# A change to a kernel

A Trainium2 kernel in raw Bass. Each change is traced through the code before it is run; then its result is given, and at the end why.

## The inputs

From the reference program:

~~~python
D_MODEL = 1024
BATCH = 1
SEQ = 512
DEPTH = 2
CHUNK = 64
HEAD_DIM = 64
CONV_WIDTH = 4
ROPE_THETA = 10000.0
EPS = 1e-6
N_BRANCH = 4
LRU_WIDTH = D_MODEL
LRU_BLOCKS = D_MODEL // HEAD_DIM
LRU_BLOCK = LRU_WIDTH // LRU_BLOCKS
LRU_C = 8.0
SSD_WIDTH = D_MODEL
SSD_HEAD_DIM = 64
SSD_HEADS = SSD_WIDTH // SSD_HEAD_DIM
SSD_GROUPS = 2
SSD_STATE = 128
SSD_CONV_CH = SSD_WIDTH + 2 * SSD_GROUPS * SSD_STATE
SWA_HEADS = D_MODEL // HEAD_DIM
SWA_KV_HEADS = 4
SWA_WIDTH = SWA_HEADS * HEAD_DIM
SWA_KV_WIDTH = SWA_KV_HEADS * HEAD_DIM
WINDOW = 128
WINDOW_CHUNKS = WINDOW // CHUNK
DIFF_HEADS = D_MODEL // (2 * HEAD_DIM)
DIFF_WIDTH = DIFF_HEADS * 2 * HEAD_DIM
Q_BLOCK = 128
IN_SIZES = (LRU_WIDTH, LRU_WIDTH,
            SSD_WIDTH, SSD_CONV_CH, SSD_HEADS,
            SWA_WIDTH, SWA_KV_WIDTH, SWA_KV_WIDTH, SWA_WIDTH,
            DIFF_WIDTH, DIFF_WIDTH, DIFF_WIDTH, DIFF_WIDTH,
            N_BRANCH * D_MODEL)
D_IN = sum(IN_SIZES)
~~~

The reference program's inputs, by name, type and shape:

~~~text
x: float32 [1, 512, 1024]
pre_norm_g: float32 [2, 1024]
w_in: float32 [2, 1024, 15376]
b_merge: float32 [2, 4096]
lru_conv_w: float32 [2, 4, 1024]
lru_conv_b: float32 [2, 1024]
lru_w_r: float32 [2, 16, 64, 64]
lru_b_r: float32 [2, 1024]
lru_w_i: float32 [2, 16, 64, 64]
lru_b_i: float32 [2, 1024]
lru_lambda: float32 [2, 1024]
ssd_conv_w: float32 [2, 4, 1536]
ssd_conv_b: float32 [2, 1536]
ssd_dt_bias: float32 [2, 16]
ssd_a_log: float32 [2, 16]
ssd_d: float32 [2, 16]
ssd_norm_g: float32 [2, 1024]
swa_sinks: float32 [2, 16]
diff_lq1: float32 [2, 64]
diff_lk1: float32 [2, 64]
diff_lq2: float32 [2, 64]
diff_lk2: float32 [2, 64]
diff_norm_g: float32 [2, 128]
w_branch: float32 [2, 4, 1024, 1024]
w_out: float32 [2, 1024, 1024]
post_norm_g: float32 [2, 1024]
~~~

## The kernel

This version passes the check below. Parts that the changes do not touch are left out, as marked.

~~~python
import math
from contextlib import ExitStack
import numpy as np
import concourse.bass as bass
from concourse import mybir
F32 = mybir.dt.float32
F16 = mybir.dt.float16
BF16 = mybir.dt.bfloat16
ACT = mybir.ActivationFunctionType
ALU = mybir.AluOpType
AX = mybir.AxisListType.X
P = 128
D = 1024
S = 512
L = 2
KT = D // P
ST = S // P
HD = 64
PW = 256
# ... lines 20 to 31 left out
PANELS = []
for _j in range(4):
    PANELS += [("xa", _j, "in", C_XA + PW * _j), ("ga", _j, "in", C_GA + PW * _j)]
PANELS += [("conv", 8, "in", C_XBC + D), ("conv", 10, "in", C_XBC + D + PW),
           ("kc", 0, "in", C_KC), ("vc", 0, "in", C_VC)]
for _g in range(2):
    PANELS += [("conv", 4 * _g, "in", C_XBC + 2 * _g * PW), ("conv", 4 * _g + 2, "in", C_XBC + (2 * _g + 1) * PW),
               ("z", 2 * _g, "in", C_Z + 2 * _g * PW), ("z", 2 * _g + 1, "in", C_Z + (2 * _g + 1) * PW)]
def _merge(n):
    out = []
    for c in range(4):
        out += [("mg", 4 * n + c, "in", C_MG + n * D + PW * c), ("br", 4 * n + c, "br", PW * c)]
    return out
PANELS += _merge(0)
for _j in range(4):
    PANELS += [("qc", _j, "in", C_QC + PW * _j), ("gc", _j, "in", C_GC + PW * _j)]
PANELS += _merge(1)
for _j in range(4):
    PANELS += [("qd", _j, "in", C_QD + PW * _j), ("vd", _j, "in", C_VD + PW * _j),
               ("kd", _j, "in", C_KD + PW * _j), ("gd", _j, "in", C_GD + PW * _j)]
PANELS += _merge(2) + _merge(3)
PANELS += [("out", c, "out", PW * c) for c in range(4)]
NP = len(PANELS)
SLOT = {(k, i): p for p, (k, i, _, _) in enumerate(PANELS)}
OUT0 = SLOT[("out", 0)]
# ... lines 57 to 60 left out
VECTOR_FREES = {"xa", "conv", "ga", "z", "gc", "gd", "br", "out"}
ROTATED = ("kc", "qc", "qd", "kd")
SSD_SLOT = [16, 17, 18, 19, 21, 22, 23, 24]
SSD_END = {20: 0, 25: 1}
TURN_OF = {SLOT[("conv", _i)] + (2 if _i == 8 else 1): _i for _i in (8, 0, 2, 4, 6)}
SWA0 = SLOT[("qc", 0)] + 3
DIFF0 = SLOT[("qd", 0)] + 5
# ... lines 68 to 78 stand in the diff
        return 8, 14
    if p in SSD_SLOT:
        return 11, 14
    return 8, 12
def splits_in(p):
    if p + 1 >= OUT0:
# ... lines 85 to 90 left out
def dve_frees(tile):
    return sum(freed_by_vector(t) for t in range(tile + 1))
def transposed_before(p):
    return sum(2 for q in range(p - 1) if PANELS[q][0] == "conv" and PANELS[q][1] != 10)
def gate_writes(tile):
    return sum(PANELS[t // 2][0] in ("ga", "z", "gc", "gd", "mg") for t in range(tile))
def gate_user(n):
    t = [t for t in range(2 * NP) if PANELS[t // 2][0] in ("ga", "z", "gc", "gd", "mg")][n]
    return t + 2 if PANELS[t // 2][0] == "mg" else t
def gate_uses(tile):
    return sum(PANELS[t // 2][0] in ("ga", "z", "gc", "gd") for t in range(tile + 1))
def conv_tiles(p):
    return 2 * sum(q < p for q in CONV_SLOTS)
K_ID, K_TRI, K_ONES, K_COS, K_SIN = 0, 128, 256, 384, 896
# ... lines 105 to 109 left out
def program(nc, x, w_in, w_branch, w_out, w_r, w_i, cols_a, cols_b, rows, post_g, consts, out):
    ctx = ExitStack()
    with ctx:
# ... lines 113 to 118 left out
        X = sb("X", [P, 11264])
        Y = sb("Y", [P, 8416])
        stage = sb("stage", [P, NS, KT, PW])
        wsp = sb("wsp", [P, NB, 2, KT, PW], F16)
        G = sb("G", [P, 2, S])
        T = sb("T", [P, 1024])
        K = sb("K", [P, K_KEPT])
# ... lines 126 to 133 left out
        PS = ctx.enter_context(nc.psum_tensor("PS", [P, 8, 512], F32))
        ident, tri, ones = (K[:, a:a + P] for a in (K_ID, K_TRI, K_ONES))
# ... lines 136 to 146 left out
        CT = X[:, 1024:2048].rearrange("p (g s) -> p g s", g=2)
# ... lines 148 to 150 left out
        sE = X[:, 0:1024].rearrange("p (e g n) -> p e g n", e=2, g=4)
        sPT = X[:, 2048:3072].rearrange("p (e g n) -> p e g n", e=2, g=4)
        sy = X[:, 4096:4608].rearrange("p (e u n) -> p e u n", e=2, u=2)
# ... lines 154 to 165 left out
        vC = Y[:, 2048:3072].rearrange("p (c n) -> p c n", c=ST)
        vE = Y[:, 7168:8192].rearrange("p (c n) -> p c n", c=ST)
        qC = [Y[:, 3072 + 1024 * b:4096 + 1024 * b].bitcast(F16).rearrange("p (u c t n) -> p t u c n", u=2, c=8, t=2) for b in range(2)]
        qC_chunks = [Y[:, 3072 + 1024 * b:4096 + 1024 * b].bitcast(F16).rearrange("p (u c n) -> p u c n", u=2, c=8) for b in range(2)]
        gC = [Y[:, 5120 + 1024 * b:6144 + 1024 * b].rearrange("p (u s) -> p u s", u=2) for b in range(2)]
# ... lines 171 to 212 left out
                "eps_set", "tables_in", "first_late"]
        names = ["next_in", "next_late", "stored", "next_turned", "next_cols", "next_hi", "wbd_zero", "wbd_in", "post_in",
                 "load0", "load1", "hi_done", "lo_done", "tile_done", "act_free", "dve_free", "gate_ready",
                 "act_chain", "dve_chain", "pool_chain",
                 "xn_T", "h_hi", "h_lo", "dt_raw", "sp_in", "sp_exp", "dta_ready", "cs_done", "cs_ready", "dec_ready", "lru_par",
                 "conv_first", "lru_gates", "lru_a", "lru_v", "lru_w", "lru_a2", "lru_vv", "lru_ww", "lru_beta", "lru_bw",
# ... lines 219 to 225 stand in the diff
        load = [s["load0"], s["load1"]]
        x_in = [s["x_in0"], s["x_in1"], s["x_in2"], s["x_in3"]]
        def split_part(p, h):
            if p < OUT0:
                return wsp[:, p % NB, h]
            return wo[:, h, :, PW * (p - OUT0):PW * (p - OUT0) + PW]
        def panel_source(p, of_layer):
            kind, i, which, c0 = PANELS[p]
            if which == "in":
                src = w_in[bass.ds(of_layer, 1), :, c0:c0 + PW]
            elif which == "br":
                src = w_branch[bass.ds(of_layer * 4 + i // 4, 1), :, c0:c0 + PW]
            else:
                src = w_out[bass.ds(of_layer, 1), :, c0:c0 + PW]
# ... lines 240 to 250 left out
        def start_tensor(pe, landed, turned):
            pe.wait_ge(landed, 64)
            pe.transpose(PS[:, 4, 0:A_N], rowsA, ident[0:A_N, 0:A_N])
            pe.transpose(PS[:, 5, 0:B_N], rowsB, ident[0:B_N, 0:B_N]).then_inc(turned, 1)
# ... lines 255 to 316 left out
        def _(sp):
# ... lines 318 to 322 left out
            for r, w in enumerate((w_r, w_i)):
                for o in range(2):
                    sp.dma_start(wbd[HD * o:HD * o + HD, :, r, HD * o:HD * o + HD],
                                 w[bass.ds(layer, 1)].rearrange("a (t o) i j -> o i (a t) j", o=2)[o])\
                        .then_inc(s["wbd_in"], 16)
            for p in range(2, NP):
                load_panel(p)
                if p >= 4 and PANELS[p - 4][0] in ROTATED:
# ... lines 331 to 333 left out
                    for t, (own, other) in enumerate(((slice(0, HD), slice(HD, P)), (slice(HD, P), slice(0, HD)))):
# ... lines 335 to 348 left out
            sp.wait_ge(s["y_lo"], 32)
# ... lines 350 to 361 left out
        def _(pe):
            def mm(o, a, b, start, stop):
                return pe.matmul(o, a, b, start=start, stop=stop, skip_group_check=True)
            def wait_bank(tile):
                if tile >= 4:
                    if freed_by_vector(tile - 4):
                        pe.wait_ge(s["dve_free"], dve_frees(tile - 4))
                    else:
                        pe.wait_ge(s["act_free"], act_frees(tile - 4))
            def operand(p):
# ... lines 372 to 374 left out
                if which == "br":
                    n = i // 4
                    if n == 1:
                        pe.wait_ge(s["yb_hi"], 8)
                        pe.wait_ge(s["yb_lo"], 8)
                    else:
                        pe.wait_ge(s["y_lo"], {0: 8, 2: 24, 3: 32}[n])
                    return Y_HI[n % 2], Y_LO[n % 2]
                return Y_HI[0], Y_LO[0]
            def beside(p, step):
# ... lines 385 to 390 stand in the diff
                    middle(p)
            def tile_product(p, u):
                b = p % NB
                tile = 2 * p + u
                hi, lo = operand(p)
                if u == 0 and 0 < p <= OUT0:
# ... lines 397 to 400 left out
                if p >= OUT0:
                    q, half = p - OUT0, slice(S * u, S * u + S)
                    for k in range(KT):
# ... lines 404 to 406 left out
                        mm(bank, a, wo[:, 0, k, half], k == 0, False)
                        mm(bank, a, wo[:, 1, k, half], False, False)
                        last = mm(bank, al, wo[:, 0, k, half], False, k == KT - 1)
                elif PANELS[p][0] in ("z", "vc", "vd"):
                    for h in range(2):
                        q = 2 * u + h
                        o = bank[:, PW * h:PW * h + PW]
                        for k in range(KT):
# ... lines 415 to 417 left out
                            mm(o, a, wsp[:, b, 0, k, :], k == 0, False)
                            mm(o, a, wsp[:, b, 1, k, :], False, False)
                            last = mm(o, al, wsp[:, b, 0, k, :], False, k == KT - 1)
                else:
                    for k in range(KT):
# ... lines 423 to 427 left out
                        mm(bank, wh, hi[:, k, :], k == 0, False)
                        mm(bank, wh, lo[:, k, :], False, False)
                        last = mm(bank, wl, hi[:, k, :], False, k == KT - 1)
                last.then_inc(s["tile_done"], 1)
            def before(p):
                if p in SSD_SLOT:
                    q = SSD_SLOT.index(p)
                    g, c = divmod(q, 4)
                    if q == 0:
                        pe.wait_ge(s["conv_silu"], 8)
                        pe.wait_ge(s["y_lo"], 8)
# ... lines 439 to 441 left out
                    if q == 4:
                        pe.wait_ge(s["yb_hi"], 4)
                        pe.wait_ge(s["yb_lo"], 4)
                    pe.wait_ge(s["xt_read"], transposed_before(p))
                    mm(PS[:, 4, 0:P], BT[:, g, c * P:c * P + P], CT[:, g, c * P:c * P + P], True, True)
                    pe.wait_ge(s["ssd_tri"], 2 * q + 2)
                    for h in range(2):
                        for part16 in range(2):
# ... lines 450 to 455 stand in the diff
                        j, i = divmod(n, 4)
                        if n == 0:
                            pe.wait_ge(s["yb_hi"], 8)
# ... lines 459 to 466 stand in the diff
                                q = qC_chunks[j % 2][:, u, 2 * i + c, :]
                                o = PS[:, 4 + 2 * e, P * (2 * c + u):P * (2 * c + u) + P]
                                if c:
                                    mm(o, q, kC[:, j % 2, j // 2, both], True, False)
                                    last = mm(o, q, kloC[:, j % 2, j // 2, both], False, True)
                                    continue
                                mm(o[:, 0:HD], q, kC[:, j % 2, j // 2, own], True, False)
                                mm(o[:, 0:HD], q, kloC[:, j % 2, j // 2, own], False, True)
                                if i:
                                    mm(o[:, HD:P], q, kC[:, j % 2, j // 2, prev], True, False)
                                    mm(o[:, HD:P], q, kloC[:, j % 2, j // 2, prev], False, True)
                                else:
                                    mm(o[:, HD:P], maskQ, maskK[:, 0:HD], True, True)
                        last.then_inc(s["sw_s"], 1)
                if DIFF0 <= p < DIFF0 + 16:
                    for e in range(2):
# ... lines 483 to 486 left out
                        if n == 0:
                            pe.wait_ge(s["sw_y"], 16)
# ... lines 489 to 494 left out
                        for t in range(2):
                            o = PS[:, 4 + 2 * e + t, 0:(i + 1) * P]
                            q, keys = qD[h2 % 2][:, t, u, i * P:i * P + P], slice(0, (i + 1) * P)
                            mm(o, q, kD[h2 % 2][:, t, u, keys], True, False)
                            mm(o, q, kloD[h2 % 2][:, t, u, keys], False, False)
                            last = mm(o[:, i * P + HD:i * P + P], maskQ, maskK[:, P + HD:PW], False, True)
                        last.then_inc(s["df_s"], 1)
            def between(p):
                if p == 0:
                    for q in range(ST):
                        for k in range(KT):
                            o = PS[:, 4, 16 * q:16 * q + 16]
                            mm(o, hT[:, 0, k, q * P:q * P + P], dtws[:, 0, k, :], k == 0, False)
                            mm(o, hT[:, 0, k, q * P:q * P + P], dtws[:, 1, k, :], False, False)
                            last = mm(o, hT[:, 1, k, q * P:q * P + P], dtws[:, 0, k, :], False, k == KT - 1)
                    last.then_inc(s["dt_raw"], 1)
                if p == 1:
                    pe.wait_ge(s["dta_ready"], 1)
                    d = dta.rearrange("p c j -> p (c j)")
                    mm(PS[:, 5, 0:64], tri, d, True, True)
                    mm(PS[:, 6, 0:64], ones, d, True, True).then_inc(s["cs_done"], 1)
                if p in SSD_SLOT:
                    q = SSD_SLOT.index(p)
                    g, c = divmod(q, 4)
                    pe.wait_ge(s["ssd_mt"], q + 1)
                    pe.wait_ge(s["ssd_x"], q + 1)
                    for j in range(8):
                        mm(PS[:, 4, HD * j:HD * j + HD], est[:, j, :], xdt[:, j, :], True, True)
                    if c > 0:
                        pe.wait_ge(s["ssd_st"], 3 * g + c)
                        last = mm(PS[:, 6, :], CT[:, g, c * P:c * P + P], state.rearrange("p j n -> p (j n)"), True, True)
# ... lines 526 to 538 stand in the diff
                        pe.wait_ge(s["df_a"], n + 1)
# ... lines 540 to 545 stand in the diff
                        t = 2 * PANELS[p - 1][1] + u
                        if t == 0:
                            pe.wait_ge(s["wbd_in"], 64)
                            pe.wait_ge(s["dec_ready"], 1)
                        if t >= 2:
                            pe.wait_ge(s["lru_w"], t - 1)
                            pe.wait_ge(s["lru_v"], t - 1)
                        pe.wait_ge(s["dve_free"], dve_frees(2 * SLOT[("xa", t // 2)] + u))
                        mm(PS[:, 4 + 2 * u, :], wbd[:, t, 0, :], cbuf[:, u, :], True, True)
                        mm(PS[:, 5 + 2 * u, :], wbd[:, t, 1, :], cbuf[:, u, :], True, True).then_inc(s["lru_gates"], 1)
            def middle(p):
                if p in TURN_OF:
                    i = TURN_OF[p]
                    for u in range(2):
                        n = [8, 0, 2, 4, 6].index(i) * 2 + u
                        pe.wait_ge(s["conv_silu"], conv_tiles(SLOT[("conv", i)]) - 8 + 1 + u)
                        if n == 0:
                            pe.wait_ge(s["y_lo"], 8)
# ... lines 564 to 568 left out
                        for q in range(ST):
                            last = pe.transpose(PS[:, 5 + 2 * u, q * P:q * P + P], src[:, q * P:q * P + P], ident)
                        last.then_inc(s["xt_done"], 1)
                if p in SSD_END:
                    g = SSD_END[p]
                    pe.wait_ge(s["ssd_norm"], g + 1)
                    pe.wait_ge(s["ssd_y"], 4 * g + 4)
                    for t in range(4):
# ... lines 577 to 595 stand in the diff
                        h2, u, i = n // 8, (n // 4) % 2, n % 4
                        pe.wait_ge(s["df_Tr"], n + 1)
                        for b in range(i + 1):
                            last = mm(PS[:, 5 + 2 * e, 0:P], dPT[:, e, P * b:P * b + P], vD[h2 % 2][:, b, P * u:P * u + P],
                                      b == 0, b == i)
                        last.then_inc(s["df_o"], 1)
                if p in DIFF_END:
                    h2 = DIFF_END[p]
                    pe.wait_ge(s["df_n"], h2 + 1)
                    for u in range(2):
                        if p < DIFF0 + 16:
                            pe.wait_ge(s["df_Tr"], 2 * (p - DIFF0) + 1 + u)
                        for i in range(4):
                            last = pe.transpose(PS[:, 4 + 2 * u, P * i:P * i + P], dO[:, 4 * u + i, :], ident)
                        last.then_inc(s["df_nT"], 1)
            for k in range(KT):
                for q in range(ST):
                    last = pe.transpose(PS[:, k, q * P:q * P + P], Mseq[:, q, k * P:k * P + P], ident)
                last.then_inc(s["xn_T"], 1)
# ... lines 615 to 621 left out
        def _(act):
# ... lines 623 to 636 left out
            def copy(o, i, scale=1.0):
                return act.activation(o, i, ACT.Copy, scale=scale)
            def evacuate(p, u):
# ... lines 640 to 643 left out
                if kind in ("ga", "z", "gc", "gd", "mg"):
                    n = gate_writes(tile)
                    if n >= 2:
                        act.wait_ge(s["dve_free"], dve_frees(gate_user(n - 2)))
# ... lines 648 to 665 left out
                elif kind in ROTATED:
# ... lines 667 to 669 left out
                    if kind == "qd" and i == 0:
                        act.wait_ge(s["y_lo"], 24)
                    copy(rraw[:, u, :], bank, IWS if kind in ("kc", "kd") else IWS / 8).then_inc(s["act_free"], 1)
                elif kind in ("vc", "vd"):
                    if kind == "vd" and i >= 2:
                        act.wait_ge(s["df_o"], 8 * (i - 1))
                    dst = vC if kind == "vc" else vD[i % 2]
                    copy(dst[:, 2 * u:2 * u + 2, :].rearrange("p c n -> p (c n)"), bank, IWS).then_inc(s["act_free"], 1)
# ... lines 678 to 683 stand in the diff
                    act.wait_ge(s["lru_par"], 1)
                    for u in range(2):
                        t = 2 * j + u
                        act.wait_ge(s["lru_gates"], t + 1)
                        link(act.activation(rbuf[:, u, :], PS[:, 4 + 2 * u], ACT.Tanh, scale=0.5, bias=halfA[:, A_BR + t:A_BR + t + 1]))
                        act.activation(abuf[:, u, :], rbuf[:, u, :], ACT.Exp, scale=nsp4[:, t:t + 1], bias=nsp4[:, t:t + 1])\
# ... lines 690 to 696 left out
                if p > 0 and PANELS[p - 1][0] == "conv":
                    for u in range(2):
                        n = conv_tiles(p - 1) + u
                        act.wait_ge(s["dve_free"], dve_frees(2 * (p - 1) + u))
# ... lines 701 to 712 left out
                    act.wait_ge(s["ssd_y"], 4 * g + 4)
                    for c in range(ST):
                        link(act.activation(est.rearrange("p j l -> p (j l)")[:, 0:S], z[g][:, c, :], ACT.Square,
                                            accum_out=gss[:, c:c + 1]))
                    act.activation(gss, gss, ACT.Sqrt, scale=1.0 / (512 * P * P), bias=eps).then_inc(s["ssd_ss"], 1)
                if SWA0 <= p < SWA0 + 8:
# ... lines 719 to 726 stand in the diff
                        act.activation(sd[:, e], sd[:, e], ACT.Exp).then_inc(s["sw_e"], 1)
                if DIFF0 <= p < DIFF0 + 16:
                    for e in range(2):
                        n = 2 * (p - DIFF0) + e
                        nk = (n % 4 + 1) * P
                        act.wait_ge(s["df_m"], n + 1)
# ... lines 733 to 740 left out
            def between(p):
                if p > 0 and PANELS[p - 1][0] == "ga":
# ... lines 743 to 745 left out
                    for u in range(2):
                        t = 2 * j + u
                        act.wait_ge(s["lru_y"], t + 1)
                        copy(Y_HI[0][:, t, :], hbuf[:, u, :]).then_inc(s["y_hi"], 1)
# ... lines 750 to 753 left out
                    act.wait_ge(s["lam_e"], 1)
                    act.activation(lsum, lsum, ACT.Exp).then_inc(s["lam_e"], 1)
                if p == 1:
                    act.wait_ge(s["cs_done"], 1)
                    act.wait_ge(s["cs_ready"], 1)
                    act.activation(ecs.rearrange("p c j -> p (c j)"), PS[:, 5, 0:64], ACT.Exp)
# ... lines 760 to 771 stand in the diff
                        nk = (n % 4 + 1) * P
                        act.wait_ge(s["df_T"], n + 1)
                        if n >= 2:
                            act.wait_ge(s["df_o"], n - 1)
                        copy(dPT[:, e, 0:nk], PS[:, 4 + 2 * e, 0:nk]).then_inc(s["df_Tr"], 1)
            def middle(p):
                if p - 1 in DIFF_END:
                    h2 = DIFF_END[p - 1]
                    for u in range(2):
                        act.wait_ge(s["df_y"], 2 * h2 + u + 1)
                        if h2 == 0 and u == 0:
                            act.wait_ge(s["tile_done"], 2 * (SLOT[("br", 7)] + 1))
                        copy(Y_HI[1][:, 2 * h2 + u, :], dy[:, u, :]).then_inc(s["y_hi"], 1)
                if p in TURN_OF:
                    i = TURN_OF[p]
                    for u in range(2):
# ... lines 788 to 790 left out
                        if i == 8:
                            copy(Bseq[:, :, P * u:P * u + P], src).then_inc(s["xt_read"], 1)
                        else:
                            t = (i + u) % 4
                            copy(xs[i // 4][:, :, P * t:P * t + P], src, 0.5).then_inc(s["xt_read"], 1)
                if p in SSD_END:
                    g = SSD_END[p]
                    for t in range(4):
                        f = 4 * g + t
                        act.wait_ge(s["ssd_T"], f + 1)
                        copy(Y_HI[1][:, f, :], PS[:, 4 + t, :], colB[:, B_NG + f:B_NG + f + 1]).then_inc(s["yb_hi"], 1)
                if p in DIFF_END:
                    act.wait_ge(s["df_nT"], 2 * DIFF_END[p] + 2)
                if DIFF0 <= p < DIFF0 + 16:
                    for e in range(2):
                        n = 2 * (p - DIFF0) + e
                        act.wait_ge(s["df_o"], n + 1)
                        copy(dO[:, n % 8, :], PS[:, 5 + 2 * e, 0:P])
# ... lines 809 to 812 left out
                if p > 0 and PANELS[p - 1][0] in ROTATED:
                    kind, i = PANELS[p - 1][0:2]
                    dst = {"kc": kC, "qc": qC[i % 2], "qd": qD[i % 2], "kd": kD[i % 2]}[kind]
                    if kind == "qc" and i >= 2:
                        act.wait_ge(s["sw_s"], 4 * (i - 1))
                    if kind in ("qd", "kd") and i >= 2:
                        act.wait_ge(s["df_s"], 8 * (i - 1))
                    if kind == "qc" and i == 0:
                        act.wait_ge(s["ssd_out"], 8)
                    act.wait_ge(s["rope_done"], rope_index(p - 1) + 1)
# ... lines 823 to 831 stand in the diff
                            act.wait_ge(s["tile_done"], 2 * (SLOT[("br", 3)] + 1))
                        copy(Y_HI[0][:, 2 * j:2 * j + 2, i * P:i * P + P], sy[:, e]).then_inc(s["y_hi"], 1)
                if PANELS[p][0] == "br" and PANELS[p][1] >= 12:
                    i = PANELS[p][1] - 12
                    for u in range(2):
                        act.wait_ge(s["m_acc"], 16 + 2 * i + u + 1)
                        if i == 0 and u == 0:
                            act.wait_ge(s["tile_done"], 2 * (SLOT[("br", 11)] + 1))
                        copy(Y_HI[0][:, 2 * i + u, :], M[:, 2 * i + u, :], 1.0 / P).then_inc(s["m_hi"], 1)
            for k in range(KT):
# ... lines 842 to 847 stand in the diff
                evacuate(p, 0)
                between(p)
                middle(p)
                evacuate(p, 1)
                after(p)
                if p >= OUT0:
# ... lines 854 to 862 left out
        def _(dve):
# ... lines 864 to 868 left out
            def stt(o, a, c, b, op0, op1):
                return dve.scalar_tensor_tensor(out=o, in0=a, scalar=c, in1=b, op0=op0, op1=op1)
            def tt(o, a, b, op):
                return dve.tensor_tensor(o, a, b, op)
            def split_lo(n):
                p = LOADS[n]
                dve.wait_ge(s["hi_done"], n)
                stt(split_part(p, 1), stage[:, n % NS], WS, split_part(p, 0), ALU.mult, ALU.subtract).then_inc(s["lo_done"], 1)
            def convolve(u, bank, taps, col, step):
                for k in (2, 1):
                    link(stt(cbuf[:, u, 3 - k:S], bank[:, 0:S - 3 + k], taps[:, col + step * k:col + step * k + 1], cbuf[:, u, 3 - k:S],
                             ALU.mult, ALU.add))
                stt(cbuf[:, u, 3:S], bank[:, 0:S - 3], taps[:, col:col + 1], cbuf[:, u, 3:S], ALU.mult, ALU.add).then_inc(s["dve_free"], 1)
            def evacuate(p, u):
                kind, i, _, _ = PANELS[p]
                tile = 2 * p + u
                bank = PS[:, tile % 4]
                if kind in ("ga", "z", "gc", "gd"):
                    dve.wait_ge(s["gate_ready"], gate_uses(tile))
                    if kind == "ga":
                        dst, g, b = gbuf[:, u, :], G[:, u], bank
                    elif kind == "z":
# ... lines 891 to 896 stand in the diff
                    dve.wait_ge(s["conv_first"], conv_tiles(p) + u + 1)
                    if kind == "xa":
                        convolve(u, bank, tapsA, 2 * i + u, 8)
                    else:
                        convolve(u, bank, tapsB, i + u, 12)
                    dve.wait_ge(s["dve_free"], dve_frees(tile))
                elif kind == "br":
# ... lines 904 to 912 left out
                    stt(dst, G[:, u], 1.0, bank, ALU.add, ALU.mult).then_inc(s["dve_free"], 1)
# ... lines 914 to 922 left out
            def softplus():
# ... lines 924 to 934 left out
                for k in (11, 9, 7, 5, 3):
                    link(stt(t, t, 1.0 / k, q, ALU.add, ALU.mult))
                link(stt(t, t, 1.0, u, ALU.add, ALU.mult))
                link(stt(sp_, t, 2.0, rl, ALU.mult, ALU.add))
                return sp_
            def scores_in(p):
                if SWA0 <= p < SWA0 + 8:
                    for e in range(2):
                        n = 2 * (p - SWA0) + e
# ... lines 944 to 946 left out
                        dve.wait_ge(s["sw_s"], n + 1)
# ... lines 948 to 951 left out
                        dve.tensor_scalar(m, m, -1.0, None, ALU.mult).then_inc(s["sw_m"], 1)
# ... lines 953 to 958 left out
            def before(p):
                if p > 0 and PANELS[p - 1][0] == "ga":
                    j = PANELS[p - 1][1]
                    for u in range(2):
                        t = 2 * j + u
                        dve.wait_ge(s["lru_a2"], t + 1)
                        stt(vbuf[:, u, :], rbuf[:, u, :], 1.0, vbuf[:, u, :], ALU.add, ALU.mult).then_inc(s["lru_vv"], 1)
                        dve.wait_ge(s["lru_w"], t + 1)
                        stt(wbuf[:, u, :], wbuf[:, u, :], 1.0, cbuf[:, u, :], ALU.add, ALU.mult).then_inc(s["lru_ww"], 1)
                    dve.wait_ge(s["lru_ww"], 2 * j + 2)
                if p > 0 and PANELS[p - 1][0] == "conv":
                    i = PANELS[p - 1][1]
                    for u in range(2):
                        n = conv_tiles(p - 1) + u - 8
                        dve.wait_ge(s["conv_tanh"], n + 1)
                        if i >= 8:
                            dst = (BT if i == 8 else CT)[:, u, :]
                            link(stt(dst, rbuf[:, u, :], 1.0, cbuf[:, u, :], ALU.add, ALU.mult))
                            dve.tensor_scalar(dst, dst, 0.5, None, ALU.mult).then_inc(s["conv_silu"], 1)
                        else:
                            if n >= 6:
                                dve.wait_ge(s["xt_done"], n - 3)
                            stt(wbuf[:, u, :], rbuf[:, u, :], 1.0, cbuf[:, u, :], ALU.add, ALU.mult).then_inc(s["conv_silu"], 1)
# ... lines 982 to 993 left out
                if SWA0 <= p < SWA0 + 8:
                    for e in range(2):
                        n = 2 * (p - SWA0) + e
                        dve.wait_ge(s["sw_e"], n + 1)
                        link(tt(srin[:, e], ssum[:, e], sd[:, e], ALU.add))
                        link(dve.reciprocal(srin[:, e], srin[:, e]))
                        tt(sE[:, e], sE[:, e], srin[:, e].unsqueeze(2).to_broadcast([P, 4, P]), ALU.mult)\
                            .then_inc(s["sw_n"], 1)
                if DIFF0 <= p < DIFF0 + 16:
                    for e in range(2):
                        n = 2 * (p - DIFF0) + e
                        nk = (n % 4 + 1) * P
                        dve.wait_ge(s["df_e"], n + 1)
                        link(dve.reciprocal(drin[:, e], dsum[:, e]))
                        link(tt(drin[:, e, 1:2], drin[:, e, 1:2], nlam, ALU.mult))
                        if n >= 2:
# ... lines 1010 to 1015 stand in the diff
                    for u in range(2):
                        t = 2 * j + u
                        dve.wait_ge(s["lru_bw"], t + 1)
                        if t >= 2:
                            dve.wait_ge(s["y_lo"], t - 1)
                        link(dve.tensor_tensor_scan(hbuf[:, u, :], abuf[:, u, :], wbuf[:, u, :], 0.0, ALU.mult, ALU.add))
                        stt(hbuf[:, u, :], hbuf[:, u, :], 1.0 / 256, gbuf[:, u, :], ALU.mult, ALU.mult).then_inc(s["lru_y"], 1)
# ... lines 1023 to 1027 left out
                if p == 0:
# ... lines 1029 to 1031 left out
                    link(stt(spw[:, 0, 0:64].rearrange("p (c j) -> p c j", c=ST), PS[:, 4, 0:64].rearrange("p (c j) -> p c j", c=ST),
# ... lines 1033 to 1036 left out
                    stt(dta, dtv, -1.0, ea.unsqueeze(1).to_broadcast([P, ST, 16]), ALU.mult, ALU.mult).then_inc(s["dta_ready"], 1)
# ... lines 1038 to 1049 left out
                    link(stt(ng2, colB[:, B_DG:B_DG + 1], 1.0 / P, rowp[:, R_LI + 1:R_LI + 2], ALU.mult, ALU.mult))
                    for t in range(2):
                        own = slice(HD * t, HD * t + HD)
# ... lines 1053 to 1062 left out
                if p in SSD_SLOT:
                    q = SSD_SLOT.index(p)
                    g, c = divmod(q, 4)
# ... lines 1066 to 1069 left out
                    elif c < 3:
                        link(tt(state, state, cdec[:, c, 8 * g:8 * g + 8].unsqueeze(2).to_broadcast([P, 8, HD]), ALU.mult))
                        tt(state.rearrange("p j n -> p (j n)"), state.rearrange("p j n -> p (j n)"), PS[:, 5, :], ALU.add)\
                            .then_inc(s["ssd_st"], 1)
                    if c > 0:
                        tt(inter[:, :, :], PS[:, 6, :].rearrange("p (j n) -> p j n", j=8),
                           ecs[:, c, 8 * g:8 * g + 8].unsqueeze(2).to_broadcast([P, 8, HD]), ALU.mult)
                    tt(yf, yf, PS[:, 4, :], ALU.add).then_inc(s["ssd_read"], 1)
                    dve.wait_ge(s["ssd_read"], q + 1)
# ... lines 1079 to 1090 stand in the diff
                    for t in range(4):
                        f = 4 * g + t
# ... lines 1093 to 1107 stand in the diff
                        dve.wait_ge(s["df_nT"], 2 * h2 + u + 1)
                        if h2 > 0:
                            dve.wait_ge(s["y_lo"], 24 + 2 * h2 - 1 + u)
                        stt(dy[:, u, :], PS[:, 4 + 2 * u, :], ng2, gD[h2 % 2][:, u, :], ALU.mult, ALU.mult).then_inc(s["df_y"], 1)
                if p > 0 and PANELS[p - 1][0] in ROTATED:
                    n = rope_index(p - 1)
                    dve.wait_ge(s["rope_sin"], n + 1)
                    tt(rcos, rcos, rswap, ALU.add).then_inc(s["rope_done"], 1)
            def after(p):
                if PANELS[p][0] == "br" and PANELS[p][1] >= 12:
                    i = PANELS[p][1] - 12
                    for u in range(2):
                        dve.wait_ge(s["m_hi"], 2 * i + u + 1)
                        stt(Y_LO[0][:, 2 * i + u, :], M[:, 2 * i + u, :], 1.0 / P, Y_HI[0][:, 2 * i + u, :], ALU.mult, ALU.subtract)\
                            .then_inc(s["m_lo"], 1)
            for k in range(KT):
                dve.wait_ge(s["h_hi"], k + 1)
                stt(hT[:, 1, k, :], PS[:, k, :], colA[:, A_G + k:A_G + k + 1], hT[:, 0, k, :], ALU.mult, ALU.subtract)\
                    .then_inc(s["h_lo"], 1)
            for p in range(NP):
                scores_in(p)
                attention = DIFF0 <= p < DIFF0 + 16 or SWA0 <= p < SWA0 + 8
                if not attention:
                    for n in splits_in(p):
                        split_lo(n)
                before(p)
# ... lines 1134 to 1139 stand in the diff
                evacuate(p, 1)
                after(p)
                if p >= OUT0:
                    q = p - OUT0
                    dve.wait_ge(s["out_sq"], 2 * q + 2)
                    tt(ss[:, q:q + 1], part[:, q, 0:1], part[:, q, 1:2], ALU.add).then_inc(s["fin_sum"], 1)
# ... lines 1146 to 1149 left out
                    for u in range(2):
                        stt(Mseq[:, q, S * u:S * u + S], PS[:, (2 * p + u) % 4], rin[:, q:q + 1], pg[:, S * u:S * u + S],
                            ALU.mult, ALU.mult).then_inc(s["dve_free"], 1)
                    dve.wait_ge(s["dve_free"], dve_frees(2 * p + 1))
# ... lines 1154 to 1160 left out
        def _(pool):
# ... lines 1162 to 1169 left out
            def triangle(q):
                g, c = divmod(q, 4)
# ... lines 1172 to 1180 left out
            def rotated_lo(p):
# ... lines 1182 to 1187 left out
                for t in range(2):
                    own = slice(HD * t, HD * t + HD)
# ... lines 1190 to 1193 left out
            for p in range(NP):
                if p > 0 and PANELS[p - 1][0] == "ga":
# ... lines 1196 to 1201 left out
                    for u in range(2):
                        t = 2 * j + u
                        pool.wait_ge(s["y_hi"], t + 1)
                        tt(Y_LO[0][:, t, :], hbuf[:, u, :], Y_HI[0][:, t, :], ALU.subtract).then_inc(s["y_lo"], 1)
                if p in SSD_SLOT:
                    q = SSD_SLOT.index(p)
                    g, c = divmod(q, 4)
# ... lines 1209 to 1216 left out
                    def head(v):
                        return v.unsqueeze(2).to_broadcast([P, 8, HD])
# ... lines 1219 to 1230 left out
                if p == SWA0 - 1:
                    pool.wait_ge(s["ssd_T"], 8)
                    pool.wait_ge(s["act_free"], act_frees(2 * SLOT[("vc", 0)] + 1))
                    pool.tensor_copy(vE[0:HD], vC[0:HD]).then_inc(s["sw_vE"], 1)
                    pool.wait_ge(s["sw_vE"], 1)
                    pool.tensor_copy(vE[HD:P, 1:ST], vC[HD:P, 0:ST - 1]).then_inc(s["sw_vE"], 1)
# ... lines 1237 to 1245 stand in the diff
                           ALU.subtract).then_inc(s["y_lo"], 1)
                if p - 1 in DIFF_END:
                    h2 = DIFF_END[p - 1]
                    for u in range(2):
                        pool.wait_ge(s["y_hi"], 24 + 2 * h2 + u + 1)
                        tt(Y_LO[1][:, 2 * h2 + u, :], dy[:, u, :], Y_HI[1][:, 2 * h2 + u, :], ALU.subtract).then_inc(s["y_lo"], 1)
                if PANELS[p][0] == "br" and PANELS[p][1] >= 4:
                    i = PANELS[p][1]
                    for u in range(2):
                        pool.wait_ge(s["dve_free"], dve_frees(2 * p + u))
# ... lines 1256 to 1265 left out
def by_chunks(kind, v):
    return v.rearrange("p u (c n) -> p u c n", n=HD) if kind == "qc" else v
def rope_index(p):
    return sum(PANELS[q][0] in ROTATED for q in range(p))
def shape_constants():
# ... lines 1271 to 1276 left out
    inv = (1.0 / (np.float32(10000.0) ** (np.arange(0, HD, 2, dtype=np.float32) / HD))).astype(np.float32)
    ang = (np.arange(S, dtype=np.float32)[None, :] * inv[i % 32][:, None]).astype(np.float32)
    k[:, K_COS:K_COS + S] = np.cos(ang)
    k[:, K_SIN:K_SIN + S] = np.sin(ang) * np.where(i % HD < 32, -1, 1)[:, None]
    for b in (0, HD):
        k[b, K_ML:K_ML + HD] = 1
        k[b + 1, K_ML + HD:K_ML + P] = 1
        k[b, K_MR:K_MR + HD] = NEG
# ... lines 1285 to 1311 left out
~~~

## The check

Each version is built for the chip and then run in the instruction-level simulator with its race detector on. The run must end, and the outputs must be finite and agree with the reference within bounds. A version can fail by a data race, a semaphore race, a deadlock, NaN or inf, wrong values, a read of memory that it has not written, or a refusal by the build. The simulator fills memory that was never written with NaN and refuses most reads of bytes that still belong to an earlier tile.

## Change 1, to the kernel above

~~~diff
--- before.py
+++ after.py
@@ -68,11 +68,10 @@
 DIFF_END = {DIFF0 + 4 * h + 4: h for h in range(4)}
 CONV_SLOTS = [p for p in range(NP) if PANELS[p][0] in ("xa", "conv")]
 GATES_AT = 2
+LOCAL_OUT_AT = 8
 def product_steps(p):
     if DIFF0 <= p < DIFF0 + 16:
         return 12, 15
-    if SWA0 <= p < SWA0 + 8:
-        return 11, 14
     if PANELS[p][0] == "ga":
         return 8, 15
     if p in SSD_END:
@@ -219,7 +218,7 @@
                  "lru_y", "y_hi", "y_lo", "conv_tanh", "conv_silu", "xt_done", "xt_read",
                  "rope_dma", "rope_sin", "rope_done", "rope_hi", "rope_lo", "rope_stack",
                  "ssd_tri", "ssd_x", "ssd_g", "ssd_exp", "ssd_mt", "ssd_y", "ssd_read", "ssd_out", "ssd_st", "ssd_ss", "ssd_norm", "ssd_T",
-                 "yb_hi", "yb_lo", "sw_vE", "sw_s", "sw_m", "sw_e", "sw_n", "sw_T", "sw_Ta", "sw_Tv", "sw_o", "sw_y",
+                 "yb_hi", "yb_lo", "sw_vE", "sw_s", "sw_m", "sw_e", "sw_n", "sw_T", "sw_Ta", "sw_o", "sw_y",
                  "lam_e", "df_s", "df_m", "df_e", "df_a", "df_T", "df_Tr", "df_o", "df_or", "df_sq", "df_n", "df_nT", "df_y",
                  "m_acc", "m_hi", "m_lo", "out_sq", "fin_sum", "fin_ss", "x_new", "pre_ss", "dta16_ready"]
         s = {n: ctx.enter_context(nc.semaphore(n)) for n in kept + names}
@@ -385,6 +384,8 @@
                 between_at, middle_at = product_steps(p)
                 if step == GATES_AT:
                     gates(p)
+                if step == LOCAL_OUT_AT:
+                    local_out(p)
                 if step == between_at:
                     between(p)
                 if step == middle_at:
@@ -450,6 +451,15 @@
                             last = mm(PS[:, 5 + h, :], strict16, dtri[:, part16, 4 * h:4 * h + 4, :].rearrange("p j l -> p (j l)"),
                                       part16 == 0, part16 == 1)
                     last.then_inc(s["ssd_g"], 1)
+                if SWA0 < p <= SWA0 + 8:
+                    for e in range(2):
+                        n = 2 * (p - 1 - SWA0) + e
+                        pe.wait_ge(s["sw_n"], n + 1)
+                        if n >= 2:
+                            pe.wait_ge(s["sw_y"], n - 1)
+                        for g in range(4):
+                            last = pe.transpose(PS[:, 5 + 2 * e, P * g:P * g + P], sE[:, e, g, :], ident)
+                        last.then_inc(s["sw_T"], 1)
                 if SWA0 <= p < SWA0 + 8:
                     for e in range(2):
                         n = 2 * (p - SWA0) + e
@@ -459,8 +469,6 @@
                             pe.wait_ge(s["yb_lo"], 8)
                         if i == 0:
                             pe.wait_ge(s["rope_stack"], stacked_after(1 + j))
-                        if n >= 2:
-                            pe.wait_ge(s["sw_y"], n - 1)
                         own, prev, both = (slice(i * P, i * P + HD), slice(i * P - HD, i * P), slice(i * P, i * P + P))
                         for c in range(2):
                             for u in range(2):
@@ -526,13 +534,6 @@
                     if c < 3:
                         last = mm(PS[:, 5, :], Bseq[:, c, g * P:g * P + P], xw.rearrange("p j n -> p (j n)"), True, True)
                     last.then_inc(s["ssd_out"], 1)
-                if SWA0 <= p < SWA0 + 8:
-                    for e in range(2):
-                        n = 2 * (p - SWA0) + e
-                        pe.wait_ge(s["sw_n"], n + 1)
-                        for g in range(4):
-                            last = pe.transpose(PS[:, 5 + 2 * e, P * g:P * g + P], sE[:, e, g, :], ident)
-                        last.then_inc(s["sw_T"], 1)
                 if DIFF0 <= p < DIFF0 + 16:
                     for e in range(2):
                         n = 2 * (p - DIFF0) + e
@@ -540,6 +541,20 @@
                         for b in range(n % 4 + 1):
                             last = pe.transpose(PS[:, 4 + 2 * e, P * b:P * b + P], dA[:, e, P * b:P * b + P], ident)
                         last.then_inc(s["df_T"], 1)
+            def local_out(p):
+                if SWA0 < p <= SWA0 + 8:
+                    for e in range(2):
+                        n = 2 * (p - 1 - SWA0) + e
+                        j, i = divmod(n, 4)
+                        if n == 0:
+                            pe.wait_ge(s["sw_vE"], 3)
+                        pe.wait_ge(s["sw_Ta"], n + 1)
+                        for c in range(2):
+                            keys = (vC if c else vE)[:, i, HD * j:HD * j + HD]
+                            for t in range(2):
+                                o = PS[HD * t:HD * t + HD, 5 + 2 * e, 0:PW].rearrange("p (u n) -> p u n", u=2)[:, :, HD * c:HD * c + HD]
+                                last = mm(o, keys, sPT[:, e, 2 * c:2 * c + 2, HD * t:HD * t + HD], True, True)
+                        last.then_inc(s["sw_o"], 1)
             def gates(p):
                 if p > 0 and PANELS[p - 1][0] == "ga":
                     for u in range(2):
@@ -577,19 +592,6 @@
                         for c in range(ST):
                             last = pe.transpose(PS[:, 4 + t, c * P:c * P + P], z[g][:, c, t * P:t * P + P], ident)
                         last.then_inc(s["ssd_T"], 1)
-                if SWA0 <= p < SWA0 + 8:
-                    for e in range(2):
-                        n = 2 * (p - SWA0) + e
-                        j, i = divmod(n, 4)
-                        if n == 0:
-                            pe.wait_ge(s["sw_vE"], 3)
-                        pe.wait_ge(s["sw_Tv" if e else "sw_Ta"], n // 2 + 1)
-                        for c in range(2):
-                            keys = (vC if c else vE)[:, i, HD * j:HD * j + HD]
-                            for t in range(2):
-                                o = PS[HD * t:HD * t + HD, 4 + 2 * e, 0:PW].rearrange("p (u n) -> p u n", u=2)[:, :, HD * c:HD * c + HD]
-                                last = mm(o, keys, sPT[:, e, 2 * c:2 * c + 2, HD * t:HD * t + HD], True, True)
-                        last.then_inc(s["sw_o"], 1)
                 if DIFF0 <= p < DIFF0 + 16:
                     for e in range(2):
                         n = 2 * (p - DIFF0) + e
@@ -678,6 +680,14 @@
                 elif kind == "out":
                     square = 3072 + S * (2 * i + u)
                     act.activation(Y[:, square:square + S], bank, ACT.Square, accum_out=part[:, i, u:u + 1]).then_inc(s["out_sq"], 1)
+            def local_turned(p):
+                if SWA0 < p <= SWA0 + 8:
+                    for e in range(2):
+                        n = 2 * (p - 1 - SWA0) + e
+                        act.wait_ge(s["sw_T"], n + 1)
+                        if n >= 2:
+                            act.wait_ge(s["sw_o"], n - 1)
+                        copy(sPT[:, e].rearrange("p g n -> p (g n)"), PS[:, 5 + 2 * e, :]).then_inc(s["sw_Ta"], 1)
             def before(p):
                 if p > 0 and PANELS[p - 1][0] == "ga":
                     j = PANELS[p - 1][1]
@@ -719,8 +729,6 @@
                     for e in range(2):
                         n = 2 * (p - SWA0) + e
                         act.wait_ge(s["sw_m"], n + 1)
-                        if n >= 2:
-                            act.wait_ge(s["sw_T"], n - 1)
                         for g in range(4):
                             act.activation(sE[:, e, g, :], PS[:, 4 + 2 * e, P * g:P * g + P],
                                            ACT.Exp, bias=sm[:, e, g:g + 1], accum_out=ssum[:, e, g:g + 1])
@@ -760,12 +768,6 @@
                     link(act.activation(cdec.rearrange("p c j -> p (c j)"), PS[:, 6, 0:64], ACT.Exp))
                     act.activation(dend.rearrange("p c j -> p (c j)"), dend.rearrange("p c j -> p (c j)"), ACT.Exp)\
                         .then_inc(s["dec_ready"], 1)
-                if SWA0 <= p < SWA0 + 8:
-                    n = 2 * (p - SWA0)
-                    act.wait_ge(s["sw_T"], n + 1)
-                    if n >= 2:
-                        act.wait_ge(s["sw_o"], n - 1)
-                    copy(sPT[:, 0].rearrange("p g n -> p (g n)"), PS[:, 5, :]).then_inc(s["sw_Ta"], 1)
                 if DIFF0 <= p < DIFF0 + 16:
                     for e in range(2):
                         n = 2 * (p - DIFF0) + e
@@ -823,9 +825,9 @@
                     for t in range(2):
                         copy(dst[HD * t:HD * t + HD, t], by_chunks(kind, rcos[HD * t:HD * t + HD])).then_inc(s["rope_hi"], 1)
             def after(p):
-                if SWA0 <= p < SWA0 + 8:
-                    for e in range(2):
-                        n = 2 * (p - SWA0) + e
+                if SWA0 < p <= SWA0 + 8:
+                    for e in range(2):
+                        n = 2 * (p - 1 - SWA0) + e
                         j, i = divmod(n, 4)
                         act.wait_ge(s["sw_y"], n + 1)
                         if n == 0:
@@ -842,6 +844,7 @@
                 act.wait_ge(s["xn_T"], k + 1)
                 copy(hT[:, 0, k, :], PS[:, k, :], colA[:, A_G + k:A_G + k + 1]).then_inc(s["h_hi"], 1)
             for p in range(NP):
+                local_turned(p)
                 for n in splits_in(p):
                     split_hi(n)
                 before(p)
@@ -891,6 +894,8 @@
                         dst = z[i // 2][:, 2 * u:2 * u + 2, PW * (i % 2):PW * (i % 2) + PW]
                         g, b = G[:, u].rearrange("p (c n) -> p c n", c=2), bank.rearrange("p (c n) -> p c n", c=2)
                     else:
+                        if kind == "gc" and i >= 2 and u == 0:
+                            dve.wait_ge(s["sw_y"], 4 * (i - 1))
                         dst, g, b = (gC if kind == "gc" else gD)[i % 2][:, u, :], G[:, u], bank
                     stt(dst, g, 1.0, b, ALU.add, ALU.mult).then_inc(s["dve_free"], 1)
                 elif kind in ("xa", "conv"):
@@ -1010,6 +1015,18 @@
                             dve.wait_ge(s["df_T"], n - 1)
                         link(dve.tensor_scalar(dA[:, e, 0:nk], dE[:, e, 0, 0:nk], drin[:, e, 0:1], None, ALU.mult))
                         stt(dA[:, e, 0:nk], dE[:, e, 1, 0:nk], drin[:, e, 1:2], dA[:, e, 0:nk], ALU.mult, ALU.add).then_inc(s["df_a"], 1)
+            def local_gated(p):
+                if SWA0 < p <= SWA0 + 8:
+                    for e in range(2):
+                        n = 2 * (p - 1 - SWA0) + e
+                        j, i = divmod(n, 4)
+                        dve.wait_ge(s["sw_o"], n + 1)
+                        if n % 4 == 0:
+                            dve.wait_ge(s["dve_free"], dve_frees(2 * SLOT[("gc", j)] + 1))
+                        if n >= 2:
+                            dve.wait_ge(s["y_lo"], 8 + n - 1)
+                        stt(sy[:, e], PS[:, 5 + 2 * e, 0:PW].rearrange("p (u n) -> p u n", u=2), 1.0 / P,
+                            gC[j % 2][:, :, i * P:i * P + P], ALU.mult, ALU.mult).then_inc(s["sw_y"], 1)
             def between(p):
                 if p > 0 and PANELS[p - 1][0] == "ga":
                     j = PANELS[p - 1][1]
@@ -1079,12 +1096,6 @@
                     if c > 0:
                         link(tt(yf, yf, inter[:, :, :].rearrange("p j n -> p (j n)"), ALU.add))
                     tt(z[g][:, c, :], z[g][:, c, :], yf, ALU.mult).then_inc(s["ssd_y"], 1)
-                if SWA0 <= p < SWA0 + 8:
-                    n = 2 * (p - SWA0) + 1
-                    dve.wait_ge(s["sw_T"], n + 1)
-                    if n >= 2:
-                        dve.wait_ge(s["sw_o"], n - 1)
-                    dve.tensor_copy(sPT[:, 1].rearrange("p g n -> p (g n)"), PS[:, 7, :]).then_inc(s["sw_Tv"], 1)
             def middle(p):
                 if p in SSD_END:
                     g = SSD_END[p]
@@ -1093,15 +1104,6 @@
                         dve.wait_ge(s["yb_hi"], f + 1)
                         stt(Y_LO[1][:, f, :], PS[:, 4 + t, :], colB[:, B_NG + f:B_NG + f + 1], Y_HI[1][:, f, :], ALU.mult, ALU.subtract)\
                             .then_inc(s["yb_lo"], 1)
-                if SWA0 <= p < SWA0 + 8:
-                    for e in range(2):
-                        n = 2 * (p - SWA0) + e
-                        j, i = divmod(n, 4)
-                        dve.wait_ge(s["sw_o"], n + 1)
-                        if n >= 2:
-                            dve.wait_ge(s["y_lo"], 8 + n - 1)
-                        stt(sy[:, e], PS[:, 4 + 2 * e, 0:PW].rearrange("p (u n) -> p u n", u=2), 1.0 / P,
-                            gC[j % 2][:, :, i * P:i * P + P], ALU.mult, ALU.mult).then_inc(s["sw_y"], 1)
                 if p in DIFF_END:
                     h2 = DIFF_END[p]
                     for u in range(2):
@@ -1134,6 +1136,7 @@
                 if attention:
                     for n in splits_in(p):
                         split_lo(n)
+                local_gated(p)
                 evacuate(p, 0)
                 between(p)
                 middle(p)
@@ -1237,9 +1240,9 @@
                     pool.wait_ge(s["sw_vE"], 2)
                     pool.tensor_copy(vE[HD:P, 0], vC[HD:P, 0]).then_inc(s["sw_vE"], 1)
                     pool.wait_ge(s["sw_vE"], 3)
-                if SWA0 <= p < SWA0 + 8:
-                    for e in range(2):
-                        n = 2 * (p - SWA0) + e
+                if SWA0 < p <= SWA0 + 8:
+                    for e in range(2):
+                        n = 2 * (p - 1 - SWA0) + e
                         j, i = divmod(n, 4)
                         pool.wait_ge(s["y_hi"], 8 + n + 1)
                         tt(Y_LO[0][:, 2 * j:2 * j + 2, i * P:i * P + P], sy[:, e], Y_HI[0][:, 2 * j:2 * j + 2, i * P:i * P + P],
~~~

### Trace

1. Hunks in order:
- New `LOCAL_OUT_AT = 8`; the SWA case leaves `product_steps`.
- Semaphore `sw_Tv` is dropped.
- `beside` calls `local_out(p)` at step 8.
- PE `before`: the sE transposes into banks 5/7 for n = 2(p-1-SWA0)+e come first, and the scores lose their `sw_y` wait.
- PE `between` and `middle` lose their SWA blocks. `local_out` writes banks 5/7 instead of 4/6.
- Act: new `local_turned`; the exp loses its `sw_T` wait; the sPT[0] copy leaves `between`; `after` is one panel later.
- DVE: new `sw_y` wait for gc; new `local_gated`; the sPT[1] copy and the sy product leave `between`/`middle`.
- Pool: the y_lo block is one panel later.

2. Slots. The panels give xa/ga 0-7, conv 8-9, kc 10, vc 11, conv/z 12-19, merge 0 20-27, qc/gc 28-35 (gc at 29, 31, 33, 35), merge 1 36-43, qd0 44. SWA0 = 31 and DIFF0 = 49. Scores run at p = 31..38 (n = 0..15), and the shifted half at p = 32..39 with the same n range. Every count therefore still ends at 16.

3. Is step 8 reached? The old values 11 and 14, and DIFF's 12 and 15, need a step count of at least 16 over the two tiles. The `beside` calls are in omitted lines. Panels 32..39 are qc, gc, mg and br, which all take the final `else` path, where the old `middle` step 14 was reached. Step 8 lies within that range.

4. Banks 5 and 7. At p=33, e=0, n=2, PE waits `sw_n >= 3` and `sw_y >= 1`, then transposes into bank 5. The previous contents were output n=0, read by DVE before `sw_y` 1. Act waits `sw_T >= 3` and copies bank 5. PE `local_out` waits `sw_Ta >= 3` before overwriting bank 5. DVE waits `sw_o >= 3` before reading. For e=1 the values are 4, 2, 4, 4, 4 on bank 7. The cycle write, read, write, read is ordered on both banks, so the collision rule of the Trainium skill's PSUM page is kept. Each `local_out` matmul is a single start/stop product, so clearing written-bits in the bank loses no partial sum.

5. Banks 4 and 6: may scores n overwrite unread scores n-2 now that the `sw_y` wait is gone? The transposes ahead of them in the same `before(p)` wait `sw_n >= n-1`. DVE raises that after `sw_e >= n-1`, and Act raises `sw_e` after its exp reads. DVE's maximum precedes `sw_m`, which Act waited for. Both readers are finished. At p=31 the transposes are absent, but n=0 waits `yb_hi` 8, whose value says SSD reads are over; `yb_lo` 8 covers DVE's.

6. sE. The exp at p writes sE[:, e] for n, with PE reads of n-2 outstanding. The removed wait was `sw_T >= n-1`. `local_turned(p)` runs first in Act's panel and waits `sw_T >= (n-2)+1`, the same value, for both e. At p=32, exp n=2 follows waits for `sw_T` 1 and 2. The transposes themselves follow `sw_n`, so they read normalised data. ssum, sd and sm are ordered through the same chain.

7. sPT. Act now writes both halves. The write for n waits `sw_o >= n-1`, which completes output n-2, the last reader. At n=0,1 the region's earlier SSD use ended before PE's p=31 waits on `yb_hi` and `yb_lo`, and `sw_T` carries that to Act. No use of `sw_Tv` remains in the printed lines.

8. gC. `local_gated` at p=32,33 reads j=0; 34,35 j=1; 36,37 j=2; 38,39 j=3. gc2 at p=33 overwrites gC[0], and `local_gated(33)` comes before `evacuate(33, 0)`. The added wait is `sw_y >= 4*(2-1) = 4`, raised by n=3 in that very `local_gated(33)`. For gc3 at p=35 the wait is 8, raised by n=7 in `local_gated(35)`. Is either wait placed ahead of its own increment? No: the call order in the loop puts `local_gated(p)` first. For reads, n%4==0 waits `dve_frees` of the gc j tile: gc0 at 29 for p=32, gc3 at 35 for p=38, all issued earlier by DVE.

9. sy. The DVE write of n waits `y_lo >= 8+n-1`, meaning Pool has subtracted n-2. Pool waited `y_hi >= 8+(n-2)+1`, so Act's read is done too. Pool's block for n-2 is in panel p-1. At p=33, n=3 needs y_lo 10: eight from the LRU plus two at Pool p=32. `y_hi` likewise gets 8 + 16 = 24 before DIFF adds to it.

10. Could a cycle form in panel p?
- PE `before(p)` needs `sw_n` from DVE `before(p-1)` and `sw_y` from DVE `local_gated(p-1)`.
- Act `local_turned(p)` needs PE `before(p)`.
- DVE `scores_in(p)` needs PE `before(p)`; Act's exp needs `sw_m`; DVE `before(p)` needs `sw_e`.
- DVE `split_lo` needs `hi_done`, which comes from Act's split after `local_turned(p)`.
- PE `local_out(p)` needs `sw_Ta` from Act and, at n = 0, `sw_vE` 3 from Pool's panel 30, which is earlier. The bank for tile 2p+1 needs tile 2p-3, a panel p-2 release.
- DVE `local_gated(p)` needs PE step 8 and Pool p-1, and Pool p-1 needs Act `after(p-1)`. `evacuate(p, 0)` follows it.
None of these points at DVE's evacuation of panel p, so no cycle closes.

11. Gates at the added end, p=39: mg38's gate tile waits for the user of mg36, `t + 2`, a br4 tile at slot 37, evacuated by DVE before panel 38. DVE `local_gated(39)` waits for y_lo of Pool 38. Pool reaches it after its br4 work at 37, which waits for DVE's panel 37. All of these are earlier.

12. Rope. Pool's SWA block waits for Act `after(p)`, as the old block did, at the same position in its panel. Act `middle(p)` waits for `rope_done`, produced by DVE `middle(p)` from `rope_sin`. The omitted placement of the rope work relative to this block is unchanged; at new panel 39 there is no rotated predecessor (slot 38 is mg), and p=31 merely loses a wait. The `sw_s` guard on qC still names scores in `before`, which did not move.

13. Lifetimes one panel longer. `local_out(39)` reads vC/vE, and gC, sy and sPT live through panel 39. Act's evacuation of qd0 at slot 44 waits `y_lo >= 24`, that is 8 + 16, so Pool has consumed every sy. vD (slot 45) comes from Act after that wait, and gD (47) follows Act's `gate_ready`. PE's first DIFF scores at 49 wait `sw_y >= 16` before banks 4-7 are written. Y_HI[0] is first written after tile_done of br3 (slot 27), and its next reader, br8, waits `y_lo` 24. Omitted lines hold the other overlays, but in slots 39-43 only merge 1 runs, whose M already coexists with SWA at 37.

14. Semaphores. `sw_Ta` has Act as its only incrementer; `sw_y` has DVE only, `sw_o` PE only, and `sw_T` PE only. Waits are monotone. A wait cannot be met by a different engine's increment.

15. Values. The index shift is uniform across PE, Act, DVE and Pool: j, i = divmod(n, 4), vC/vE block i, gC[j%2] and Y rows 2j, 2j+1 all match. The 1/P factor and layout are carried over, with bank 5+2e used by both writer and reader. The operands stay legal: Act reads PSUM into SBUF, DVE has one PSUM input plus SBUF gC, and Pool touches SBUF only.

16. Weighing. No fault was found. The riskiest accesses are the reuse of banks 5/7 for both transposes and outputs, closed by `sw_y >= n-1` with `sw_Ta >= n+1`, and the score banks without their old wait, closed by the preceding `sw_n` wait. The residual doubt is in omitted overlays and in where `beside` is called. The forecast is that the version passes.

Verdict before the run: it passes the check (chance of passing: 90 in 100).

### Result

The version passed the check. It also gave the right result on a Trainium2 chip.

## Why change 1 passed

A near version failed with a data race:

~~~text
RaceCondition: Single-core race (core 0)
READ(Y) without proper synchronization with prior op WRITE(Y) which is DVE instruction #346, but this READ is only synchronized with DVE instructions through #343.
Prior Instruction I-9036 : DVE TensorScalarPtr wait:S[gate_ready]>=21 out=[dt.float32@Y_set+5120:[[8416, 128], [1, 512]]] in=[dt.float32@G_set:[[1024, 128], [1, 512]], 1, dt.float32@PS_set+1024:[[4096, 128], [1, 512]]] op0=AluOpType.add reverse0=False op1=AluOpType.mult reverse1=False apply_transpose=False is_tensor_scalar_addr=False is_scalar_tensor_tensor=True is_tensor_tensor_scan=False negate_second_output=False  update:S[dve_free]++1
[cut]
~~~

From that version to this one:

~~~diff
--- before.py
+++ after.py
@@ -895,4 +895,6 @@
                         g, b = G[:, u].rearrange("p (c n) -> p c n", c=2), bank.rearrange("p (c n) -> p c n", c=2)
                     else:
+                        if kind == "gc" and i >= 2 and u == 0:
+                            dve.wait_ge(s["sw_y"], 4 * (i - 1))
                         dst, g, b = (gC if kind == "gc" else gD)[i % 2][:, u, :], G[:, u], bank
                     stt(dst, g, 1.0, b, ALU.add, ALU.mult).then_inc(s["dve_free"], 1)
@@ -1014,4 +1016,16 @@
                         link(dve.tensor_scalar(dA[:, e, 0:nk], dE[:, e, 0, 0:nk], drin[:, e, 0:1], None, ALU.mult))
                         stt(dA[:, e, 0:nk], dE[:, e, 1, 0:nk], drin[:, e, 1:2], dA[:, e, 0:nk], ALU.mult, ALU.add).then_inc(s["df_a"], 1)
+            def local_gated(p):
+                if SWA0 < p <= SWA0 + 8:
+                    for e in range(2):
+                        n = 2 * (p - 1 - SWA0) + e
+                        j, i = divmod(n, 4)
+                        dve.wait_ge(s["sw_o"], n + 1)
+                        if n % 4 == 0:
+                            dve.wait_ge(s["dve_free"], dve_frees(2 * SLOT[("gc", j)] + 1))
+                        if n >= 2:
+                            dve.wait_ge(s["y_lo"], 8 + n - 1)
+                        stt(sy[:, e], PS[:, 5 + 2 * e, 0:PW].rearrange("p (u n) -> p u n", u=2), 1.0 / P,
+                            gC[j % 2][:, :, i * P:i * P + P], ALU.mult, ALU.mult).then_inc(s["sw_y"], 1)
             def between(p):
                 if p > 0 and PANELS[p - 1][0] == "ga":
@@ -1091,13 +1105,4 @@
                         stt(Y_LO[1][:, f, :], PS[:, 4 + t, :], colB[:, B_NG + f:B_NG + f + 1], Y_HI[1][:, f, :], ALU.mult, ALU.subtract)\
                             .then_inc(s["yb_lo"], 1)
-                if SWA0 < p <= SWA0 + 8:
-                    for e in range(2):
-                        n = 2 * (p - 1 - SWA0) + e
-                        j, i = divmod(n, 4)
-                        dve.wait_ge(s["sw_o"], n + 1)
-                        if n >= 2:
-                            dve.wait_ge(s["y_lo"], 8 + n - 1)
-                        stt(sy[:, e], PS[:, 5 + 2 * e, 0:PW].rearrange("p (u n) -> p u n", u=2), 1.0 / P,
-                            gC[j % 2][:, :, i * P:i * P + P], ALU.mult, ALU.mult).then_inc(s["sw_y"], 1)
                 if p in DIFF_END:
                     h2 = DIFF_END[p]
@@ -1132,4 +1137,5 @@
                     for n in splits_in(p):
                         split_lo(n)
+                local_gated(p)
                 evacuate(p, 0)
                 between(p)
~~~

The weak point is gC, which has two buffers. The shift by one panel puts products n = 2, 3, which read `gC[0]` for j = 0, in panel 33. That is the panel where gc2 writes `gC[0]` again. This version calls `local_gated(p)` before `evacuate(p, 0)`, so the old values are read first. `dve.wait_ge(s["sw_y"], 4 * (i - 1))`, here 4, then orders the overwrite behind all four reads. gc3 in panel 35 waits for 8 in the same way. The wait on `dve_free` at `n % 4 == 0` orders each new buffer's reads behind its writes.

The near version kept the product in `middle(p)`, after `evacuate(p, 0)`. Its message names the write: Y+5120 is the first half of `gC[0]`, PS+1024 is bank 2, and `gate_ready` 21 is gc2 with u = 0. The reader's own line is cut. It is likely product n = 2 in panel 33, synchronized only through #343 while the write is #346. A semaphore wait alone at that place would have read gc2's gate in the u = 0 half for j = 0, so the move was needed too (not run). The rule comes from the message and from the VectorE skill page: DVE program order does not make a same-engine read-after-write safe.

In the kernel before the change, panels 31 and 32 finished j = 0 before panel 33.

The trace in hindsight. The forecast was right. Step 8 decided it: it took gc2 at panel 33 and gc3 at panel 35, found the waits 4 and 8, and saw that `local_gated(p)` runs ahead of `evacuate(p, 0)`. Step 16 ranked the reuse of banks 5 and 7 above gC, although the near run broke on gC. Steps 3, 12 and 13 rested partly on left-out lines: the `beside` calls, the rope work and the other overlays. The result settles those doubts for this version, both in the simulator and on the chip.

To carry over. When the reader of a double-buffered tile is moved one panel later, find the panel where the same buffer is filled again. Check that the last read comes first in the engine's program, and that a semaphore wait orders the refill behind it and the new reads behind the refill.
